# A change to a kernel

A Trainium2 kernel in Tile. Each change is traced through the code before it is run; then its result is given, and at the end why.

## The inputs

From the reference program:

~~~python
D_MODEL = 1024
BATCH = 1
SEQ = 1024
DEPTH = 1
ATTN_WIDTH = D_MODEL // 2
ATTN_HEAD_DIM = 64
N_ATTN_HEADS = ATTN_WIDTH // ATTN_HEAD_DIM
MLSTM_WIDTH = D_MODEL - ATTN_WIDTH
N_MLSTM_HEADS = 4
MLSTM_HEAD_DIM = MLSTM_WIDTH // N_MLSTM_HEADS
MLSTM_CHUNK = 64
CONV_WIDTH = 4
DILATED_PATTERNS = ((128, 1), (512, 4), (2048, 16))
ATTN_BLOCK = 128
ATTN_SCALE = ATTN_HEAD_DIM ** -0.5
D_FF = ((8 * D_MODEL // 3 + 255) // 256) * 256
N_MOD = 6
RMS_EPS = 1e-6
IN_SPLITS = (ATTN_WIDTH, ATTN_WIDTH, ATTN_WIDTH,
             MLSTM_WIDTH, MLSTM_WIDTH, MLSTM_WIDTH,
             MLSTM_WIDTH,
             N_MLSTM_HEADS, N_MLSTM_HEADS)
IN_COLS = sum(IN_SPLITS)
kernel_name = "hymba_dilated_attn_mlstm_adaln_block"
_drawn_inputs = setup_inputs
def setup_inputs(seed: int = 0) -> dict:
    key = jax.random.key(seed)
    ks = jax.random.split(key, 20)
    f32 = jnp.float32
    D = D_MODEL
    def nrm(k, shape, scale):
        return jax.random.normal(k, shape, f32) * scale
    b_ada = nrm(ks[15], (DEPTH, N_MOD * D), 0.02)
    gate_cols = jnp.zeros((N_MOD, D), f32).at[2].set(1.0).at[5].set(1.0).reshape(-1)
    b_ada = b_ada + gate_cols
    f_bias = jnp.linspace(3.0, 6.0, N_MLSTM_HEADS, dtype=f32)[None, :]
    return {
        "x": nrm(ks[0], (BATCH, SEQ, D), 1.0),
        "c": nrm(ks[1], (BATCH, D), 1.0),
        "g_mix": 1.0 + nrm(ks[2], (DEPTH, D), 0.02),
        "w_in": nrm(ks[3], (DEPTH, D, IN_COLS), D ** -0.5),
        "w_conv": nrm(ks[4], (DEPTH, CONV_WIDTH, 2 * MLSTM_WIDTH), CONV_WIDTH ** -0.5),
        "b_conv": nrm(ks[5], (DEPTH, 2 * MLSTM_WIDTH), 0.02),
        "b_igate": nrm(ks[6], (DEPTH, N_MLSTM_HEADS), 0.1),
        "b_fgate": f_bias + nrm(ks[7], (DEPTH, N_MLSTM_HEADS), 0.1),
        "q_norm_g": 1.0 + nrm(ks[8], (DEPTH, ATTN_HEAD_DIM), 0.02),
        "k_norm_g": 1.0 + nrm(ks[9], (DEPTH, ATTN_HEAD_DIM), 0.02),
        "mlstm_norm_g": 1.0 + nrm(ks[10], (DEPTH, MLSTM_WIDTH), 0.02),
        "w_out": nrm(ks[11], (DEPTH, D, D), D ** -0.5),
        "g_ffn": 1.0 + nrm(ks[12], (DEPTH, D), 0.02),
        "w_gate": nrm(ks[13], (DEPTH, D, D_FF), D ** -0.5),
        "w_up": nrm(ks[14], (DEPTH, D, D_FF), D ** -0.5),
        "w_down": nrm(ks[16], (DEPTH, D_FF, D), D_FF ** -0.5),
        "w_ada": nrm(ks[17], (DEPTH, D, N_MOD * D), 0.1 * D ** -0.5),
        "b_ada": b_ada,
    }
def setup_inputs(seed=0):
    import zlib
    import numpy as np
    out = dict(_drawn_inputs(seed))
    spreads = {}
    factors = {'g_mix': 4.175,
     'b_conv': 55.541,
     'b_igate': 200.0,
     'q_norm_g': 8.0,
     'k_norm_g': 8.0,
     'mlstm_norm_g': 18.813,
     'g_ffn': 4.129}
    for name, (base, spread) in spreads.items():
        noise = np.random.default_rng([zlib.crc32(name.encode()), seed]).standard_normal(out[name].shape)
        drawn = base * np.exp(spread * noise) if base else spread * noise
        out[name] = __import__('jax').numpy.asarray(drawn.astype(out[name].dtype))
    for name, factor in factors.items():
        out[name] = (out[name] * factor).astype(out[name].dtype)
    return out
~~~

## The kernel

This version passes the check below. Parts that the changes do not touch are left out, as marked.

~~~python
import math
from contextlib import ExitStack
import concourse.bass as bass
import concourse.tile as tile
from concourse import mybir
from concourse._compat import with_exitstack
from concourse.masks import make_identity
F32 = mybir.dt.float32
FR = mybir.dt.float32r
BF = mybir.dt.bfloat16
AF = mybir.ActivationFunctionType
OP = mybir.AluOpType
AX = mybir.AxisListType
P = 128
T = 1024
NT = T // P
D = 1024
ND = D // P
HALF = 512
DFF = 2816
NF = DFF // P
EPS = 1e-6
BIG = 1e30
SLAB = 1040
NSLAB = 39
NORM_ACT, POOL_SPLITS = 1, "c"
NS, NTH, AHEAD, DEPTH = 4, 3, 1, 1
LEAD, LATE, EARLY, PAUSE = 4, 2, 1, 6
NDVE, NPOOL, XLATE = (6,) * 8, (2,) * 8, 0
FETCH = "x0123 a0 x4567 w0 a1 w1 a234567"
LA, LB, LC = 3, 2, 6
L1, L1M, L2, L3 = 2.5, 1, 3, 1
LQ, LQ1, LQ2 = 0, 2, 4
WM, WA, WL, WQ, R2 = 180, 160, 42, 20, 0.8
GA = (0, 0, 2, 7, 10, 16, 20, 24)
PRE = 0
QSCALE = 64 ** -0.5
KSCALE = 128 ** -0.5
IN_GROUPS = ([("vm0", (5 * HALF,), 256), ("vm1", (5 * HALF + 256,), 264)]
             + [(f"c{j}", (3 * HALF + j * P,), P) for j in range(8)]
             + [(f"og{h}", (6 * HALF + h * P,), P) for h in range(4)]
             + [(f"qk{p}", (p * P, HALF + p * P), 256) for p in range(4)]
             + [(f"va{p}", (2 * HALF + p * 256,), 256) for p in range(2)])
PATTERNS = ((128, 1), (512, 4), (2048, 16))
@with_exitstack
def hymba_block(ctx, tc, x, vecs, gate_bias, w_in, w_out, w_gu, w_down, w_ada_m, w_ada, b_ada,
                mask_tab, causal_tab, onehot_tab, out, dbg=None):
    nc = tc.nc
    x, out, w_out, w_down = x[0], out[0], w_out[0], w_down[0]
    consts = ctx.enter_context(tc.tile_pool(name="consts", bufs=1))
    slabs = ctx.enter_context(tc.tile_pool(name="slabs", bufs=NSLAB))
    raws = ctx.enter_context(tc.tile_pool(name="raws", bufs=2))
    psum = ctx.enter_context(tc.tile_pool(name="psum", bufs=1, space=bass.MemoryType.PSUM))
    banks = {"g": 2, "s": 3, "t": 2, "v": 1}
    count = [0]
    lab = ['init']
    def slab(shape, dt=F32, p=P):
        count[0] += 1
        t = slabs.tile([p] + list(shape), dt, tag="slab", name=f"{lab[0]}_slab{count[0]}")
        return t
    def bank(tag, shape=(512,), p=P):
        count[0] += 1
        return psum.tile([p] + list(shape), F32, tag=tag, bufs=banks[tag], name=f"{lab[0]}_ps{tag}{count[0]}")
    def work(pool, tag, shape, dt=F32, bufs=1, p=P):
        count[0] += 1
        return pool.tile([p] + list(shape), dt, tag=tag, bufs=bufs, name=f"{lab[0]}_{tag}{count[0]}")
    def dump(name, ap):
        if dbg is not None and name in dbg:
            nc.sync.dma_start(dbg[name], ap)
    clock = [0.0]
    rate = {}
    def drive(*parts):
        live = [[n, g, c, 0.0] for n, g, c in parts]
        idle = 0
        while live:
            for it in sorted(live, key=lambda it: it[3] / it[2]):
                lab[0] = it[0]
                try:
                    got = next(it[1])
                except StopIteration:
                    live.remove(it)
                    break
                if got is not None:
                    it[3] += got * rate.get(it[0], 1)
                    clock[0] += got
                    idle = 0
                    break
            else:
                idle += 1
                clock[0] += 0.2
                assert idle < 200, "nothing can go on"
    def until(t):
        while clock[0] < t:
            yield None
    bg = []
    def tick(n=1):
        for _ in range(n):
            while bg:
                was = lab[0]
                lab[0] = "ada"
                try:
                    next(bg[0])
                    break
                except StopIteration:
                    bg.pop(0)
                finally:
                    lab[0] = was
    PS = {c: nc.gpsimd if c in POOL_SPLITS else nc.vector for c in "wcomv"}
    mm = nc.tensor.matmul
    def mm3(o, a, b, start, stop):
        mm(o, a[0], b[0], start=start, stop=False)
        mm(o, a[0], b[1], start=False, stop=False)
        mm(o, a[1], b[0], start=False, stop=stop)
    ident = consts.tile([P, P], F32, name="ident")
    make_identity(nc, ident)
    identb = consts.tile([P, P], BF, name="identb")
    make_identity(nc, identb)
    ones = consts.tile([P, P], F32, name="ones")
    nc.gpsimd.memset(ones, 1.0)
    mhalf = consts.tile([P, 1], F32, name="mhalf")
    nc.gpsimd.memset(mhalf, -0.5)
    def h_load(k):
        ada[k] = [slab([4, 2, P]) for _ in range(2)]
        for i in range(2):
            nc.sync.dma_start(ada[k][i], w_ada_m[k, :, i])
    def load_x(t):
        x_t[t] = slab([D])
        nc.sync.dma_start(x_t[t], x[t * P:(t + 1) * P, :])
    def load_vm0():
        i = len(wvm_raw)
        wvm_raw.append(raws.tile([P, 4, 256], F32, tag="raw", name=f"rawvm{i}"))
        nc.sync.dma_start(wvm_raw[i], w_in[:, i * 1024:i * 1024 + 1024].rearrange("p (k n) -> p k n", n=256))
# ... lines 133 to 137 left out
    fetch = {"x": lambda t: load_x(t), "a": lambda k: h_load(k), "w": lambda i: load_vm0()}
    for what in FETCH.split():
        for i in what[1:]:
            fetch[what[0]](int(i))
    gb_row = consts.tile([1, 8], F32, name="gb_row")
# ... lines 143 to 145 left out
    cols = consts.tile([P, P], F32, name="cols")
# ... lines 147 to 149 left out
    qg_c = consts.tile([P, 1], F32, name="qg_c")
    nc.vector.tensor_scalar(qg_c, cols[:, 116:117], -QSCALE, None, op0=OP.mult)
    kg_c = cols[:, 117:118]
    mgh_c = consts.tile([P, 4], F32, name="mgh_c")
    nc.vector.tensor_scalar(mgh_c, mg_c, 0.5, None, op0=OP.mult)
    sc1_m = consts.tile([P, ND], F32, name="sc1_m")
    nc.vector.tensor_scalar(sc1_m, b_ada_c[:, 8:16], 1.0, None, op0=OP.add)
    sc1_f = consts.tile([P, ND], F32, name="sc1_f")
    nc.vector.tensor_scalar(sc1_f, b_ada_c[:, 32:40], 1.0, None, op0=OP.add)
    th_c = consts.tile([P, ND], F32, name="th_c")
    nc.scalar.activation(th_c, c_c, AF.Tanh, scale=0.5)
    hc = consts.tile([P, ND], F32, name="hc")
    nc.vector.tensor_scalar(hc, c_c, 0.5, None, op0=OP.mult)
    cs = consts.tile([P, ND], F32, name="cs")
    nc.vector.scalar_tensor_tensor(cs, th_c, 1.0, hc, op0=OP.add, op1=OP.mult)
    def rstd(ssq, n, bufname):
        r = consts.tile([P, 1], F32, name=bufname)
        nc.gpsimd.tensor_scalar(r, ssq, 1.0 / n, EPS, op0=OP.mult, op1=OP.add)
        nc.gpsimd.tensor_tensor(r, r, mhalf, op=OP.pow)
        return r
    def row_norm(src, dst, tag):
        junk = work(spool, "junk", [D], bufs=2)
        ssq = consts.tile([P, 1], F32, name=f"ssq_{tag}")
        nc.scalar.activation(junk, src, AF.Square, accum_out=ssq)
        r = rstd(ssq, D, f"r_{tag}")
        nc.vector.tensor_scalar(dst, src, r, None, op0=OP.mult)
    spool_cm = tc.tile_pool(name='spool', bufs=1)
    spool = spool_cm.__enter__()
    def x_norm(hf):
        for t in range(4 * hf, 4 * hf + 4):
            row_norm(x_t[t], x_t[t], f"x{t}")
    def split(dst_h, dst_l, src, eng=None):
        nc.scalar.copy(dst_h, src)
        (eng or nc.vector).tensor_tensor(dst_l, src, dst_h.bitcast(F32), op=OP.subtract)
    def load_w(src, n, nk=ND, eng=None):
        per = min(nk, 1024 // n)
        raw = []
        def fetch(k0):
            kk = min(per, nk - k0)
            raw.append(raws.tile([P, kk, n], F32, tag="raw", name=f"{lab[0]}_raw{count[0]}_{k0}"))
            nc.sync.dma_start(raw[-1], src[:, k0 * n:(k0 + kk) * n].rearrange("p (k n) -> p k n", n=n))
        def finish():
            got = []
            for k0 in range(0, nk, per):
                if k0 // per >= len(raw):
                    fetch(k0)
                kk = min(per, nk - k0)
                h, l = slab([kk, n], FR), slab([kk, n], FR)
                split(h, l, raw[k0 // per], eng)
                got += [(h[:, j, :], l[:, j, :]) for j in range(kk)]
            return got
# ... lines 201 to 204 left out
    at = 0
# ... lines 206 to 208 left out
    def load_in(name, eng=None):
        at, n = w_in_at[name]
        return load_w(w_in[:, at:at + ND * n], n, eng=eng)
    hT = []
    mod = consts.tile([P, 2, ND], F32, name="mod")
    wvm = []
    lab[0] = 'start'
    def split_vm0():
        raw = wvm_raw[len(wvm) // 4]
        h, l = slab([4, 256], FR), slab([4, 256], FR)
        split(h, l, raw)
        wvm.extend((h[:, j, :], l[:, j, :]) for j in range(4))
    acc4 = [bank(tag, [2, 256]) for tag in ("g", "g", "s", "s")]
    def h_ada(k):
        acc = []
        for kt in range(NDVE[k] + NPOOL[k]):
            src = ada[k][kt // 4][:, kt % 4]
            c = cs[:, kt:kt + 1]
            if kt == 0:
                acc.append(work(spool, "a0", [2, P], bufs=4))
                nc.vector.tensor_scalar(acc[0], src, c, None, op0=OP.mult)
            elif kt < NDVE[k]:
                nc.vector.scalar_tensor_tensor(acc[0], src, c, acc[0], op0=OP.mult, op1=OP.add)
            else:
                nc.gpsimd.tensor_tensor(src, src, c[:, :, None].to_broadcast([P, 2, P]), op=OP.mult)
                if kt > NDVE[k]:
                    nc.gpsimd.tensor_tensor(src, src, acc[1], op=OP.add)
                    acc[1] = src
                else:
                    acc.append(src)
        part[k] = acc
    def h_mod(k):
        pm = bank("v", [2])
        for s in range(2):
            terms = [(ada[k][kt // 4][:, kt % 4, s, :], cs[:, kt:kt + 1]) for kt in range(NDVE[k] + NPOOL[k], ND)]
            terms += [(a[:, s, :], ones[:, 0:1]) for a in part[k]]
            for i, (u, c) in enumerate(terms):
                mm(pm[:, s:s + 1], u, c, start=i == 0, stop=i == len(terms) - 1)
        nc.vector.scalar_tensor_tensor(mod[:, 0, k:k + 1], pm[:, 0:1], sc1_m[:, k:k + 1], gmix_c[:, k:k + 1],
                                       op0=OP.add, op1=OP.mult)
        nc.vector.tensor_tensor(mod[:, 1, k:k + 1], pm[:, 1:2], b_ada_c[:, k:k + 1], op=OP.add)
    def h_t(k, hf):
        if len(hT) == k:
            hT.append([None, None])
        pt = bank("t", [4, P])
        for j in range(4):
            nc.tensor.transpose(pt[:, j, :], x_t[hf * 4 + j][:, k * P:(k + 1) * P], ident)
        hT[k][hf] = modulated(pt, mod, k, work(spool, "hw", [HALF], bufs=3))
    def modulated(pt, m, k, hw):
        nc.scalar.activation(hw, pt.rearrange("p a b -> p (a b)"), AF.Identity,
                             bias=m[:, 1, k:k + 1], scale=m[:, 0, k:k + 1])
        d = slab([2, HALF], FR)
        split(d[:, 0, :], d[:, 1, :], hw)
        return d
    def h_mm(k, hf):
        wh, wl = wvm[k]
        for t in range(4 * hf, 4 * hf + 4):
            st = [hT[k][t // 4][:, i, (t % 4) * P:(t % 4 + 1) * P] for i in range(2)]
            o = acc4[t // 2][:, t % 2, :]
            first, last = k == 0 and t % 2 == 0, k == ND - 1 and t % 2 == 1
            mm(o, st[0], wh, start=first, stop=False)
            mm(o, st[0], wl, start=False, stop=False)
            mm(o, st[1], wh, start=False, stop=last)
    part = {}
    first = []
    x_norm(0)
    h_ada(0)
    h_mod(0)
    if not XLATE:
        x_norm(1)
    split_vm0()
    h_ada(1)
    h_t(0, 0)
    if not XLATE:
        h_t(0, 1)
    for k in range(ND):
        if k + 2 < ND:
            h_ada(k + 2)
        if k + 1 < ND:
            h_mod(k + 1)
            h_t(k + 1, 0)
            if k >= XLATE:
                h_t(k + 1, 1)
        h_mm(k, 0)
        if k >= XLATE:
            h_mm(k, 1)
        if k + 1 == XLATE:
            x_norm(1)
            for i in range(k + 2):
                h_t(i, 1)
            for i in range(k + 1):
                h_mm(i, 1)
        if k == 1:
            split_vm0()
    vt = [[slab([4, 2, 130]) for _ in range(2)] for _ in range(2)]
    for hp in range(2):
        for hf in range(2):
            nc.gpsimd.memset(vt[hp][hf][:, :, :, 128:129], 1.0)
            nc.gpsimd.memset(vt[hp][hf][:, :, :, 129:130], 0.0)
    for b in range(4):
        nc.scalar.copy(vt[0][b // 2][:, 2 * (b % 2):2 * (b % 2) + 2, :, 0:128],
                       acc4[b].rearrange("p a (h d) -> p a h d", h=2))
    spool_cm.__exit__(None, None, None)
    def feat(w, hf):
        o = bank("g")
        for k in range(ND):
            mm3(o, w[k], [hT[k][hf][:, i, :] for i in range(2)], k == 0, k == ND - 1)
        return o
    def tok(o, w, t):
        for k in range(ND):
            mm3(o, [hT[k][t // 4][:, i, (t % 4) * P:(t % 4 + 1) * P] for i in range(2)], w[k], k == 0, k == ND - 1)
    def chain(items, early=False):
        n_all = len(items)
        fetched = {0: items[0][0]()}
        w = fetched[0]()
        if early and n_all > 1:
            fetched[1] = items[1][0]()
        for i, (_, n, body) in enumerate(items):
            after_this = i + 1 < n_all
            ready = None
            def prepare():
                if i + 1 not in fetched:
                    fetched[i + 1] = items[i + 1][0]()
                r = fetched[i + 1]()
                if early and i + 2 < n_all:
                    fetched[i + 2] = items[i + 2][0]()
                return r
            if early and after_this:
                ready = prepare()
            for j, cost in enumerate(body(w)):
                if after_this and i + 1 not in fetched and j >= n // LEAD:
                    fetched[i + 1] = items[i + 1][0]()
                if after_this and ready is None and j >= n - LATE:
                    ready = prepare()
                tick()
                yield cost
            if after_this:
                w = ready or prepare()
    gates = consts.tile([P, NT, 8], F32, name="gates")
    pg = bank("v", [8])
    mm(pg, ones[0:1, :], gb_row, start=True, stop=True)
    gbias = consts.tile([P, 8], F32, name="gbias")
    nc.vector.tensor_copy(gbias, pg)
    def vm1(w):
        for t in range(NT):
            o = bank("g", [264])
            tok(o, w, t)
            nc.scalar.copy(vt[1][t // 4][:, t % 4, :, 0:128], o[:, 0:256].rearrange("p (h d) -> p h d", h=2))
            nc.vector.tensor_tensor(gates[:, t, :], o[:, 256:264], gbias, op=OP.add)
            yield 2.7
    fl = lambda t: t.rearrange("p a b -> p (a b)")
    ml = {}
    def gate_seq(pool):
        small = lambda n, shape: consts.tile([P] + shape, F32, name=n)
# ... lines 363 to 379 left out
        for src, dst in ((gates, Aa), (lf, Bc)):
            for hf in range(2):
                pt = bank("t", [4, P], p=4)
                for j in range(4):
                    nc.tensor.transpose(pt[:, j, :], src[:, hf * 4 + j, 0:4], ident)
                nc.scalar.copy(dst[:, hf * 4:hf * 4 + 4, :], pt)
        yield 0.5
        M = slab([NT, P], p=4)
        zero = consts.tile([4, P], F32, name="zero")
# ... lines 389 to 391 left out
        RT = slab([NT, P])
# ... lines 393 to 395 left out
        Mp = consts.tile([4, NT + 1], F32, name="Mp")
# ... lines 397 to 405 left out
        nc.gpsimd.tensor_tensor(RT[96:100], Bc, M, op=OP.add)
        nM = slab([NT, P], FR, p=64)
        nc.gpsimd.memset(nM.bitcast(F32), 0.0)
        nc.vector.tensor_scalar(nM[0:4], M, -1.0, None, op0=OP.mult)
        nc.vector.scalar_tensor_tensor(nM[32:36], M, -1.0, nM[0:4].bitcast(F32), op0=OP.mult, op1=OP.subtract)
        dec = consts.tile([4, NT], F32, name="dec")
# ... lines 412 to 415 left out
        ohr = pool.tile([64, 4, P], FR, name="ohr")
        nc.vector.tensor_copy(ohr, oh)
        ca_f = consts.tile([P, P], F32, name="ca_f")
        nc.sync.dma_start(ca_f, causal_tab)
        ca_b = consts.tile([P, P], BF, name="ca_b")
        nc.vector.tensor_copy(ca_b, ca_f)
        pd = bank("v", [4, NT])
        for h in range(4):
            mm(pd[:, h, :], oh[0:4, h, :], dec, start=True, stop=True)
        decb = small("decb", [4, NT])
        nc.vector.tensor_copy(decb, pd)
        yield 0.3
        aT, wT, inT, eT = (small(n, [NT, 4]) for n in ("aT", "wT", "inT", "eT"))
        for hf in range(2):
            pt = bank("t", [4, P])
            for j in range(4):
                nc.tensor.transpose(pt[:, j, :], RT[:, hf * 4 + j, :], ident)
            sl = slice(hf * 4, hf * 4 + 4)
            nc.vector.tensor_copy(aT[:, sl, :], pt[:, :, 0:4])
            nc.scalar.activation(wT[:, sl, :], pt[:, :, 32:36], AF.Exp)
# ... lines 436 to 443 left out
    def ada_acc(sec, acc):
        for kt in range(ND):
            wa = slab([D])
            nc.sync.dma_start(wa, w_ada[0, kt * P:(kt + 1) * P, sec * D:(sec + 1) * D])
            if kt == 0:
                nc.vector.tensor_scalar(acc, wa, cs[:, 0:1], None, op0=OP.mult)
            else:
                nc.vector.scalar_tensor_tensor(acc, wa, cs[:, kt:kt + 1], acc, op0=OP.mult, op1=OP.add)
            yield
    gt = {}
    def pause(n):
        for _ in range(n):
            yield
    def ada_row(sec):
# ... lines 458 to 465 left out
        for hf in range(2):
            sl = slice(hf * HALF, hf * HALF + HALF)
            o = bank("v")
            mm(o, ones, acc[:, sl], start=True, stop=True)
            nc.scalar.copy(dst[:, sl], o)
    modf = consts.tile([P, 2, ND], F32, name="modf")
    def ada_cols():
        for i, sec in ((0, 4), (1, 3)):
# ... lines 474 to 478 left out
            for k in range(ND):
                mm(o[:, k:k + 1], acc[:, k * P:(k + 1) * P], ones[:, 0:1], start=True, stop=True)
            if i == 0:
                nc.vector.tensor_tensor(modf[:, 0, :], o, sc1_f, op=OP.add)
                nc.vector.tensor_tensor(modf[:, 0, :], modf[:, 0, :], gffn_c, op=OP.mult)
            else:
                nc.vector.tensor_tensor(modf[:, 1, :], o, b_ada_c[:, 24:32], op=OP.add)
    mix = [None] * ND
    def conv_body(pool, h, part):
        chunk = 4 * part + h
        def body(w):
# ... lines 490 to 495 left out
            for hf in range(2):
                o = feat(w, hf)
                o0 = hf * HALF
                nc.scalar.copy(cr[:, 3 + o0:3 + o0 + HALF], o)
                y = dst[hf][:, part, :]
                nc.scalar.activation(y, cr[:, o0 + 3:o0 + 3 + HALF], AF.Identity, bias=bconv_c[:, chunk:chunk + 1],
                                     scale=tap(3))
                for j in range(3):
                    nc.vector.scalar_tensor_tensor(y, cr[:, o0 + j:o0 + j + HALF], tap(j), y,
                                                   op0=OP.mult, op1=OP.add)
                th = work(pool, "cth", [HALF], bufs=2)
                nc.scalar.activation(th, y, AF.Tanh, scale=0.5)
                nc.vector.scalar_tensor_tensor(y, th, 1.0, y, op0=OP.add, op1=OP.mult)
                yield 5.2
        return lambda: load_in(f"c{chunk}", PS["c"]), 2, body
    def og_body(h):
        def body(w):
            sgm[h] = sg = slab([T])
            for hf in range(2):
                o = feat(w, hf)
                sl = slice(hf * HALF, hf * HALF + HALF)
                nc.scalar.activation(sg[:, sl], o, AF.Tanh, scale=0.5)
                nc.vector.tensor_scalar(sg[:, sl], sg[:, sl], 1.0, mgh_c[:, h:h + 1], op0=OP.add, op1=OP.mult)
                yield 5.2
        return lambda: load_in(f"og{h}", PS["c"]), 2, body
    qkm, sgm = {}, {}
    def m_items(pool, h):
        return [conv_body(pool, h, 0), conv_body(pool, h, 1), og_body(h)]
    def mlstm(pool, h):
        while h not in sgm or "eT" not in ml:
            yield None
        qk, sg = qkm[h], sgm[h]
        nM, ohr, ca_b, aT, wT, inT, eT, decb = (ml[n] for n in ("nM", "ohr", "ca_b", "aT", "wT", "inT", "eT", "decb"))
        state = None
        for hf in range(2):
            q = [qk[hf][:, 0, j * P:(j + 1) * P] for j in range(4)]
# ... lines 532 to 534 left out
            pdm = bank("s")
            sl = slice(hf * HALF, hf * HALF + HALF)
            mm(pdm, ohr[:, h, :], fl(nM)[:, sl], start=True, stop=False)
            mm(pdm, identb, ca_b[:, None, :].to_broadcast([P, 4, P]), start=False, stop=True)
            dt = work(pool, "dt", [4, P], bufs=2)
            for j in range(4):
                nc.scalar.activation(dt[:, j, :], pdm[:, j * P:(j + 1) * P], AF.Exp, bias=aT[:, c0 + j, h:h + 1])
            ps = bank("s", [4, P])
            for j in range(4):
                mm(ps[:, j, :], k[j], q[j], start=True, stop=True)
            sd = work(pool, "sd", [4, P], bufs=2)
            nc.vector.tensor_tensor(sd, ps, dt, op=OP.mult)
            pk = bank("t", [4, P])
            for j in range(4):
                nc.tensor.transpose(pk[:, j, :], k[j], ident)
            kt = work(pool, "kt", [4, P], bufs=2)
            nc.scalar.copy(kt, pk)
            wv = work(pool, "wv", [4, 130], bufs=2)
            nc.gpsimd.tensor_tensor(wv, v, wT[:, c0:c0 + 4, h:h + 1].to_broadcast([P, 4, 130]), op=OP.mult)
            yield 1.8
            yield from until(clock[0] + LA)
            num = work(pool, "num", [4, 130], bufs=2)
            for j2 in range(2):
                pu = bank("s", [2, 130])
                js = (2 * j2, 2 * j2 + 1)
                for i, j in enumerate(js):
                    if c0 + j < NT - 1:
                        mm(pu[:, i, :], kt[:, j, :], wv[:, j, :], start=True, stop=True)
                p1 = bank("s", [2, 130])
                for i, j in enumerate(js):
                    mm(p1[:, i, :], sd[:, j, :], v[:, j, :], start=True, stop=True)
                p2 = bank("v", [2, 130])
                an = work(pool, "an", [2, 130], bufs=2)
                yield 0.9
                yield from until(clock[0] + LB)
                for i, j in enumerate(js):
                    cc = c0 + j
                    if cc > 0:
                        mm(p2[:, i, :], q[j], state, start=True, stop=True)
                        nc.scalar.activation(an[:, i, :], p2[:, i, :], AF.Copy, scale=inT[:, cc, h:h + 1])
                    else:
                        nc.gpsimd.memset(an[:, i, :], 0.0)
                    if cc < NT - 1:
                        new = work(pool, "st", [130], bufs=3)
                        if cc == 0:
                            nc.vector.tensor_copy(new, pu[:, i, :])
                        else:
                            nc.vector.scalar_tensor_tensor(new, state, decb[:, h, cc:cc + 1], pu[:, i, :],
                                                           op0=OP.mult, op1=OP.add)
                        state = new
                nc.vector.tensor_tensor(num[:, 2 * j2:2 * j2 + 2, :], p1, an, op=OP.add)
                yield 0.4
            den, ssq, r2 = (work(pool, n, [4, 1], bufs=2) for n in ("den", "ssq", "r2"))
            nq = num[:, :, 128:129]
            nc.vector.scalar_tensor_tensor(den, nq, -1.0, nq, op0=OP.mult, op1=OP.max)
            nc.vector.tensor_tensor(den, den, eT[:, c0:c0 + 4, h:h + 1], op=OP.max)
            nc.vector.reciprocal(den, den)
            hn = work(pool, "hn", [4, P], bufs=2)
            for j in range(4):
                nc.scalar.activation(hn[:, j, :], num[:, j, 0:128], AF.Square, accum_out=ssq[:, j, :])
# ... lines 595 to 603 left out
    def mlstm_out():
        for _ in range(8):
            while not turned:
                yield None
            h, hf, hn, at = turned.pop(0)
            yield from until(at)
            sl = slice(hf * HALF, hf * HALF + HALF)
            if hf == 0:
                mix[4 + h] = slab([T])
            po = bank("t", [4, P])
            for j in range(4):
                nc.tensor.transpose(po[:, j, :], hn[:, j, :], ident)
            nc.vector.tensor_tensor(mix[4 + h][:, sl], fl(po), sgm[h][:, sl], op=OP.mult)
            yield 0.5
    raw_qk, raw_v, qkn, vhl = {}, {}, {}, {}
    def tok_body(name, raws_, key, hfs=(0, 1)):
        def body(w):
            for hf in hfs:
                raw = slab([4, 256])
                for b in range(2):
                    o = bank("g", [2, 256])
                    for i in range(2):
                        tok(o[:, i, :], w, hf * 4 + b * 2 + i)
                    nc.scalar.copy(raw[:, 2 * b:2 * b + 2, :], o)
                    if b:
                        raws_[key, hf] = raw
                    yield 5.2
        return lambda: load_in(name, PS["w"]), 2 * len(hfs), body
    def qk_norm(pool, p, hf):
        while (p, hf) not in raw_qk:
            yield None
        raw = raw_qk[p, hf]
        sq = slab([4, 256])
        nc.scalar.activation(sq, raw, AF.Square)
        yield 0.02
        yield from until(clock[0] + LQ1)
        ss = work(pool, "ss", [16], bufs=2)
        nc.vector.tensor_reduce(ss, sq.rearrange("p a (h d) -> p (a h) d", d=64), axis=AX.X, op=OP.add)
        nc.gpsimd.tensor_scalar(ss, ss, 1.0 / 64, EPS, op0=OP.mult, op1=OP.add)
        nc.gpsimd.tensor_tensor(ss, ss, mhalf.to_broadcast([P, 16]), op=OP.pow)
        yield 0.02
        yield from until(clock[0] + LQ2)
        rv = raw.rearrange("p a (h d) -> p (a h) d", d=64)
        nc.vector.tensor_tensor(rv, rv, ss[:, :, None].to_broadcast([P, 16, 64]), op=OP.mult)
        yield 0.05
        yield from until(clock[0] + LQ)
        out_ = []
        for i, g in enumerate((qg_c, kg_c)):
            dst = slab([2, HALF], FR)
            out_.append(dst)
            pt = bank("t", [4, P])
            for j in range(4):
                nc.tensor.transpose(pt[:, j, :], raw[:, j, i * P:(i + 1) * P], ident)
            pf = fl(pt)
            nc.scalar.activation(dst[:, 0, :], pf, AF.Copy, scale=g)
            nc.vector.scalar_tensor_tensor(dst[:, 1, :], pf, g, dst[:, 0, :].bitcast(F32),
                                           op0=OP.mult, op1=OP.subtract)
            yield 0.5
        qkn[p, hf] = tuple(out_)
    def v_split(pp, hf):
        while (pp, hf) not in raw_v:
            yield None
        vh, vl = slab([4, 256], FR), slab([4, 256], FR)
        split(vh, vl, raw_v[pp, hf], PS['v'])
        vhl[pp, hf] = (vh, vl)
        yield 0.05
    def attention(pool, units):
        flight, state, open_ = [], {}, {}
        def scores(p, m, e):
            q = qkn[p, m // 2][0]
            k = [qkn[p, i][1] for i in range(m // 2 + 1)]
            r = slice(e * 64, e * 64 + 64)
            probs = []
            both = work(pool, "s", [2, HALF], bufs=NS) if m < 2 else None
            for qt in (2 * m, 2 * m + 1):
                n = (qt + 1) * P
                s = both[:, qt % 2, :] if m < 2 else work(pool, "s", [T], bufs=NS)
                mins = work(pool, "mins", [2], bufs=6)
                qs = [q[r, i, (qt % 4) * P:(qt % 4 + 1) * P] for i in range(2)]
                for ch in range((n + 511) // 512):
                    w = min(512, n - ch * 512)
                    o = bank("s")
                    mm3(o[:, 0:w], qs, [k[ch][r, i, 0:w] for i in range(2)], True, True)
                    b0 = 896 - P * qt + ch * 512
                    nc.vector.tensor_tensor_reduce(s[:, ch * 512:ch * 512 + w], o[:, 0:w], btab[:, b0:b0 + w],
                                                   1.0, 3e38, OP.add, OP.min, mins[:, ch:ch + 1])
                if n > 512:
                    nc.vector.tensor_tensor(mins[:, 0:1], mins[:, 0:1], mins[:, 1:2], op=OP.min)
                z = work(pool, "z", [1], bufs=6)
                nc.scalar.activation(s[:, 0:n], s[:, 0:n], AF.Exp, bias=mins[:, 0:1], scale=-1.0, accum_out=z)
                nc.vector.reciprocal(z, z)
                if qt % 2 == NORM_ACT:
                    nc.scalar.activation(s[:, 0:n], s[:, 0:n], AF.Copy, scale=z)
                else:
                    nc.vector.tensor_scalar(s[:, 0:n], s[:, 0:n], z, None, op0=OP.mult)
                probs.append(s)
            return probs
        def turn(m, probs, j0):
            lastp = j0 == 2 * m
            blocks = [(j, i) for j in range(2) for i in range(2) if not (lastp and j and not i)]
            pt = bank("t", [4, P])
            for b, (j, i) in enumerate(blocks):
                nc.tensor.transpose(pt[:, b, :], probs[i][:, (j0 + j) * P:(j0 + j + 1) * P], ident)
            th = work(pool, "th", [HALF], FR, bufs=NTH)
            tl = work(pool, "tl", [HALF], FR, bufs=NTH)
            n = len(blocks) * P
            split(th[:, 0:n], tl[:, 0:n], fl(pt)[:, 0:n])
            return th, tl
        def value(p, m, e, j0, t, pv):
            v = [vhl[p // 2, i] for i in range(m // 2 + 1)]
            vc = slice((p % 2) * P, (p % 2) * P + P)
            for j in range(2):
                kb = j0 + j
                st = [v[kb // 4][i][:, kb % 4, vc] for i in range(2)]
                short = j0 == 2 * m and j
                mm3(pv[:, e, P if short else 0:256], st, [h[:, j * 256:j * 256 + (P if short else 256)] for h in t],
                    kb == 0, kb == 2 * m + 1)
        held, nxt = [0], [0]
        size = lambda u: 1 if units[u][1] < 2 else 2
        def ahead(u):
            while nxt[0] < len(units) and nxt[0] <= u + AHEAD and held[0] + size(nxt[0]) <= NS:
                p, m, e = units[nxt[0]]
                if (p, m // 2) not in qkn:
                    return
                state[nxt[0]] = scores(p, m, e)
                open_[nxt[0]] = clock[0]
                held[0] += size(nxt[0])
                nxt[0] += 1
                yield 0.62 * (m + 0.75)
        pending = []
        pv = [None]
        def finish_one():
            u, j0, t, at = pending.pop(0)
            p, m, e = units[u]
            yield from until(at + L2)
            if j0 == 0 and e == 0:
                yield from until(open_.get("pv", 0) + L3)
                pv[0] = bank("v", [2, 256])
            value(p, m, e, j0, t, pv[0])
            if j0 == 2 * m:
                units_done[0] += 1
                if e == 1:
                    if mix[p] is None:
                        mix[p] = slab([T])
                    for ee in range(2):
                        r = slice(ee * 64, ee * 64 + 64)
                        nc.scalar.copy(mix[p][r, m * 256:(m + 1) * 256], pv[0][r, ee, :])
                    open_["pv"] = clock[0]
                    if m % 2:
                        done.add((p, m // 2))
            yield 0.5 if j0 == 2 * m else 0.64
        for u, (p, m, e) in enumerate(units):
            for j0 in range(0, 2 * m + 1, 2):
                yield from ahead(u)
                while u not in state or (p // 2, m // 2) not in vhl:
                    if pending:
                        yield from finish_one()
                    else:
                        yield None
                    yield from ahead(u)
                yield from until(open_[u] + L1 + L1M * m)
                t = turn(m, state[u], j0)
                if j0 == 2 * m:
                    held[0] -= size(u)
                    del state[u]
                pending.append((u, j0, t, clock[0]))
                yield 0.43
                while len(pending) > DEPTH:
                    yield from finish_one()
        while pending:
            yield from finish_one()
    done = set()
    def when(n):
        while units_done[0] < n:
            yield None
    units_done = [0]
    xm = [None] * NT
    def w_out_load(ks):
        def load():
            raw = []
            for kk in ks:
                raw.append(raws.tile([P, D], F32, tag="raw", name=f"rawo{kk}"))
                nc.sync.dma_start(raw[-1], w_out[kk * P:(kk + 1) * P, :])
                nc.gpsimd.tensor_tensor(raw[-1], raw[-1], gt[2], op=OP.mult)
            def finish():
                ws = {}
                for kk, r in zip(ks, raw):
                    h, l = slab([D], FR), slab([D], FR)
                    split(h, l, r, PS['o'])
                    ws[kk] = (h, l)
                return ws
            return finish
        return load
    def mix_split(kk, hf):
        d = slab([2, HALF], FR)
        split(d[:, 0, :], d[:, 1, :], mix[kk][:, hf * HALF:(hf + 1) * HALF], PS['m'])
        return d
    def w_out_tiles(ks, ws, hf, first):
        mx = {kk: mix_split(kk, hf) for kk in ks}
        for t in range(4 * hf, 4 * hf + 4):
            if first:
                xm[t] = slab([D])
                nc.sync.dma_start(xm[t], x[t * P:(t + 1) * P, :])
            ts = slice((t % 4) * P, (t % 4) * P + P)
            for ch in range(2):
                sl = slice(ch * HALF, ch * HALF + HALF)
                o = bank("g")
                for kk in ks:
                    mm3(o, [mx[kk][:, i, ts] for i in range(2)], [ws[kk][i][:, sl] for i in range(2)],
                        kk == ks[0], kk == ks[-1])
                nc.vector.tensor_tensor(xm[t][:, sl], o, xm[t][:, sl], op=OP.add)
            yield t
    def need(n):
        while not all(v in done for v in n):
            yield None
    kept = {}
    def w_out_body(ks, hfs, first, wait):
        def body(ws):
            rate["mm"] = R2
            kept.update(ws)
            yield from need(wait)
            for hf in hfs:
                for _ in w_out_tiles(ks, ws, hf, first):
                    yield 1.3 * len(ks)
            if len(hfs) == 2:
                for k in ks:
                    del kept[k]
        return w_out_load(ks), 4 * len(hfs), body
    h2T = [[None] * 2 for _ in range(ND)]
    def normed(t):
        n = slab([D])
        ssq = consts.tile([P, 1], F32, name=f"ssq_m{t}")
        nc.scalar.activation(n, xm[t], AF.Square, accum_out=ssq)
        r = rstd(ssq, D, f"r_m{t}")
        nc.vector.tensor_scalar(n, xm[t], r, None, op0=OP.mult)
        return n
    def h2_half(hf, xn):
        for k in range(ND):
            pt = bank("t", [4, P])
            for j in range(4):
                nc.tensor.transpose(pt[:, j, :], xn[j][:, k * P:(k + 1) * P], ident)
            h2T[k][hf] = modulated(pt, modf, k, slab([HALF]))
            yield 0.45
    def last_out(ks, ws, hf, wait, filler=()):
        yield from need(wait)
        xn = []
        for t in w_out_tiles(ks, ws, hf, False):
            xn.append(normed(t))
            yield 1.3 * len(ks)
        for g in filler:
            yield from g
        yield from h2_half(hf, xn)
    prods, wgu = {}, {}
    def gate_up(f, hf):
        res = []
        for i, tag in enumerate("gs"):
            o = bank(tag)
            for k in range(ND):
                mm3(o, wgu[f][i][k], [h2T[k][hf][:, j, :] for j in range(2)], k == 0, k == ND - 1)
            res.append(o)
            yield 5.2
        sp = slab([2, HALF])
        nc.scalar.activation(sp[:, 0, :], res[0], AF.Silu)
        nc.vector.tensor_tensor(sp[:, 1, :], res[1], sp[:, 0, :], op=OP.mult)
        prods[f, hf] = d = slab([2, HALF], FR)
        split(d[:, 0, :], d[:, 1, :], sp[:, 1, :])
    def load_gu(f):
        wgu[f] = [load_w(w_gu[f, :, i], P)() for i in range(2)]
    def load_down(pool, fs):
        wd = []
        for f in fs:
            raw = raws.tile([P, D], F32, tag="raw", name=f"rawd{f}")
            nc.sync.dma_start(raw, w_down[f * P:(f + 1) * P, :])
            nc.gpsimd.tensor_tensor(raw, raw, gt[5], op=OP.mult)
            h, l = work(pool, "wd", [D], FR, bufs=4), work(pool, "wd", [D], FR, bufs=4)
            split(h, l, raw)
            wd.append((h, l))
        return wd
    def down(fs, wd, final):
        for t in range(NT):
            for hf in range(2):
                sl = slice(hf * HALF, hf * HALF + HALF)
                o = bank("ttv"[(2 * t + hf) % 3])
                for i, f in enumerate(fs):
                    pt = prods[f, t // 4]
                    ts = slice((t % 4) * P, (t % 4 + 1) * P)
                    mm3(o, (pt[:, 0, ts], pt[:, 1, ts]), (wd[i][0][:, sl], wd[i][1][:, sl]),
                        i == 0, i == len(fs) - 1)
                nc.vector.tensor_tensor(xm[t][:, sl], o, xm[t][:, sl], op=OP.add)
                if final:
                    nc.sync.dma_start(out[t * P:(t + 1) * P, sl], xm[t][:, sl])
    def run(label, gen):
        lab[0] = label
        for _ in gen:
            pass
    def after(*gens):
        for g in gens:
            yield from g
    def rest(ws):
        for _ in w_out_tiles([6, 7], ws, 1, False):
            yield 2.6
    def tail():
        ws = w_out_load([2, 3])()()
        kept.update(ws)
        w67 = {k: kept.pop(k) for k in (6, 7)}
        yield from last_out([2, 3], ws, 0, ((2, 0), (3, 0)), (rest(w67),))
        for f in range(PRE):
            load_gu(f)
            yield from gate_up(f, 0)
        load_gu(PRE)
        all4 = [0, 1, 2, 3]
        yield from last_out(all4, {k: kept.pop(k) for k in all4}, 1, tuple((p, 1) for p in range(4)),
                            (gate_up(PRE, 0),))
    with tc.tile_pool(name="mwork", bufs=1) as pool:
        drive(("vm2", chain([(lambda: load_in("vm1"), 8, vm1)]), 21))
        bg.append(ada_cols())
        items = [it for h in range(4) for it in m_items(pool, h)]
        items += [tok_body("qk0", raw_qk, 0), tok_body("va0", raw_v, 0)]
        drive(("min", chain(items, EARLY), 165),
              ("ml", after(gate_seq(pool), *[mlstm(pool, h) for h in range(4)]), WL), ("mo", mlstm_out(), 4))
    tick(99)
    dump("hm", mix[5])
    with tc.tile_pool(name="awork", bufs=1) as pool:
        btab = pool.tile([P, T], F32, name="btab")
# ... lines 928 to 931 left out
        early = [tok_body(n, d, i, (hf,)) for hf in range(2)
                 for n, d, i in (("qk1", raw_qk, 1), ("qk2", raw_qk, 2), ("va1", raw_v, 1), ("qk3", raw_qk, 3))]
        items = early + [w_out_body([4, 5], (0, 1), True, ()), w_out_body([6, 7], (0,), False, ()),
                         w_out_body([0, 1], (0,), False, ((0, 0), (1, 0)))]
# ... lines 936 to 939 left out
        att = [attention(pool, [(p, 2 * hf + m, e) for hf in range(2) for p in range(4) for m in range(2) for e in range(2)])]
        drive(("mm", after(chain(items), tail()), WM), ("at", after(*att), WA), ("qn", after(*pre), WQ))
        tick(99)
    with tc.tile_pool(name="fwork", bufs=1) as pool:
        for f in range(NF):
            if (f, 0) not in prods:
                run("gu", gate_up(f, 0))
            if f + 1 < NF and f + 1 not in wgu:
                lab[0] = "gu"
                load_gu(f + 1)
# ... lines 950 to 953 left out
            elif f:
                run("dn", down((f - 2, f - 1), wd, False) or ())
        run("dn", down((NF - 2, NF - 1), wd, True) or ())
_OUTS = [((1, T, D), 'float32')]
def _tables():
    import numpy as np
    d = np.arange(P)[:, None] + 896 - np.arange(T)[None, :]
    mult = sum(((d >= 0) & (d <= win) & (d % dil == 0)).astype(np.int64) for win, dil in PATTERNS)
    tab = np.where(mult > 0, -np.log(np.maximum(mult, 1)), BIG).astype(np.float32)
    s = np.arange(P)
    causal = np.where(s[:, None] > s[None, :], -BIG, 0.0).astype(np.float32)
    onehot = np.zeros((64, 4, P), np.float32)
    for h in range(4):
        onehot[[h, 32 + h], h] = 1.0
    return {"mask_tab": tab, "causal_tab": causal, "onehot_tab": onehot}
def _layout(a):
# ... lines 970 to 972 left out
    at = 0
# ... lines 974 to 978 left out
    def tiles(w, n):
        k, m = w.shape
        return np.ascontiguousarray(w.reshape(k // P, P, m // n, n).transpose(2, 1, 0, 3)).reshape(m // n, P, -1)
    w_in = a["w_in"][0]
    groups = []
    for name, starts, n in IN_GROUPS:
        m = n if len(starts) == 1 else n // len(starts)
        if name == "vm1":
            w = np.concatenate([w_in[:, starts[0]:starts[0] + 256], w_in[:, 7 * HALF:]], axis=1)
# ... lines 988 to 998 left out
def kernel(**inputs):
# ... lines 1000 to 1007 left out
    for name, a in named.items():
        arrays[f"in_{name}_dram"] = a
        args.append(nc.dram_tensor(f"in_{name}_dram", a.shape, _mybir.dt.from_np(a.dtype), kind="ExternalInput").ap())
    for i, (shape, dtype) in enumerate(_OUTS):
        dt = _mybir.dt.from_np(_np.dtype(dtype))
        args.append(nc.dram_tensor(f"out_{i}_dram", shape, dt, kind="ExternalOutput").ap())
# ... lines 1014 to 1019 left out
~~~

## The check

Each version is built for the chip and then run in the instruction-level simulator with its race detector on. The run must end, and the outputs must be finite and agree with the reference within bounds. A version can fail by a data race, a semaphore race, a deadlock, NaN or inf, wrong values, a read of memory that it has not written, or a refusal by the build. The simulator fills memory that was never written with NaN and refuses most reads of bytes that still belong to an earlier tile. Tile gives a tile its slot at its first write; tiles of one tag take their slots in the order in which the code first writes them, while other ready work may be reordered; a deadlock over slots is found when the kernel is built.

## Change 1, to the kernel above

~~~diff
--- before.py
+++ after.py
@@ -26,8 +26,8 @@
 NORM_ACT, POOL_SPLITS = 1, "c"
 NS, NTH, AHEAD, DEPTH = 4, 3, 1, 1
 LEAD, LATE, EARLY, PAUSE = 4, 2, 1, 6
-NDVE, NPOOL, XLATE = (6,) * 8, (2,) * 8, 0
-FETCH = "x0123 a0 x4567 w0 a1 w1 a234567"
+NDVE, NPOOL, XLATE = (6,) * 8, (2,) * 8, 1
+FETCH = "x01 a0 x23 w0 a1 x4567 w1 a234567"
 LA, LB, LC = 3, 2, 6
 L1, L1M, L2, L3 = 2.5, 1, 3, 1
 LQ, LQ1, LQ2 = 0, 2, 4
@@ -270,7 +270,6 @@
             mm(o, st[0], wl, start=False, stop=False)
             mm(o, st[1], wh, start=False, stop=last)
     part = {}
-    first = []
     x_norm(0)
     h_ada(0)
     h_mod(0)
@@ -663,9 +662,11 @@
     def v_split(pp, hf):
         while (pp, hf) not in raw_v:
             yield None
-        vh, vl = slab([4, 256], FR), slab([4, 256], FR)
-        split(vh, vl, raw_v[pp, hf], PS['v'])
-        vhl[pp, hf] = (vh, vl)
+        raw = raw_v[pp, hf].rearrange("p a (h d) -> p a h d", d=64)
+        for i in range(2):
+            v = slab([4, 2, P], FR)
+            split(v[:, :, :, 0:64], v[:, :, :, 64:128], raw[:, :, 2 * i:2 * i + 2, :], PS['v'])
+            vhl[2 * pp + i, hf] = v
         yield 0.05
     def attention(pool, units):
         flight, state, open_ = [], {}, {}
@@ -710,14 +711,14 @@
             split(th[:, 0:n], tl[:, 0:n], fl(pt)[:, 0:n])
             return th, tl
         def value(p, m, e, j0, t, pv):
-            v = [vhl[p // 2, i] for i in range(m // 2 + 1)]
-            vc = slice((p % 2) * P, (p % 2) * P + P)
+            v = [vhl[p, i] for i in range(m // 2 + 1)]
             for j in range(2):
                 kb = j0 + j
-                st = [v[kb // 4][i][:, kb % 4, vc] for i in range(2)]
                 short = j0 == 2 * m and j
-                mm3(pv[:, e, P if short else 0:256], st, [h[:, j * 256:j * 256 + (P if short else 256)] for h in t],
-                    kb == 0, kb == 2 * m + 1)
+                for i, h in enumerate(t):
+                    mm(pv[:, e, P if short else 0:256], v[kb // 4][:, kb % 4, e, :],
+                       h[:, j * 256:j * 256 + (P if short else 256)],
+                       start=kb == 0 and i == 0, stop=kb == 2 * m + 1 and i == 1)
         held, nxt = [0], [0]
         size = lambda u: 1 if units[u][1] < 2 else 2
         def ahead(u):
@@ -746,16 +747,16 @@
                     if mix[p] is None:
                         mix[p] = slab([T])
                     for ee in range(2):
-                        r = slice(ee * 64, ee * 64 + 64)
-                        nc.scalar.copy(mix[p][r, m * 256:(m + 1) * 256], pv[0][r, ee, :])
+                        nc.vector.tensor_tensor(mix[p][ee * 64:ee * 64 + 64, m * 256:(m + 1) * 256],
+                                                pv[0][0:64, ee, :], pv[0][64:128, ee, :], op=OP.add)
                     open_["pv"] = clock[0]
                     if m % 2:
                         done.add((p, m // 2))
-            yield 0.5 if j0 == 2 * m else 0.64
+            yield 0.33 if j0 == 2 * m else 0.43
         for u, (p, m, e) in enumerate(units):
             for j0 in range(0, 2 * m + 1, 2):
                 yield from ahead(u)
-                while u not in state or (p // 2, m // 2) not in vhl:
+                while u not in state or (p, m // 2) not in vhl:
                     if pending:
                         yield from finish_one()
                     else:
~~~

### Trace

1. The diff in order.
 - `XLATE` goes 0 to 1 and `FETCH` is reordered. This touches the order of x, ada and raw loads (tags `slab`, `raw`) and the opening loop.
 - `first = []` is removed.
 - `v_split` writes two slabs `[4, 2, P]` under keys `(2 * pp + i, hf)`, with hi in columns 0:64 and lo in 64:128.
 - `value` issues two matmuls per key block into `pv`, not three.
 - The evacuation of `pv` (tag `v`, one bank) becomes a VectorE add of two PSUM halves into `mix[p]`.
 - Two yields change, and the wait key becomes `(p, m // 2)`.

2. `FETCH`. The tokens `x01 a0 x23 w0 a1 x4567 w1 a234567` still name x 0..7, a 0..7 and two w.
 - `load_vm0` takes its index from `len(wvm_raw)`, so raw 0 comes before raw 1, and two raws fit `bufs=2`.
 - First writes of `slab` are 8 for x and 16 for ada, with `rows` ahead of them 25 of 39, so no DMA in this list waits for a slot. The order is harmless.

3. `XLATE = 1`, run by hand.
 - Before the loop: `x_norm(0)`, `h_ada(0)`, `h_mod(0)`, `split_vm0()`, `h_ada(1)`, `h_t(0, 0)`.
 - k=0: `h_ada(2)`, `h_mod(1)`, `h_t(1, 0)`, `h_mm(0, 0)`. The test `k + 1 == XLATE` then holds, so `x_norm(1)`, `h_t(0, 1)`, `h_t(1, 1)` and `h_mm(0, 1)` follow.
 - k=1: `h_t(2, 0)`, `h_t(2, 1)`, both `h_mm(1, ..)`, then the second `split_vm0()`.
 - k=7: no `h_t`, both `h_mm(7, ..)`.
 - Is any half of `hT` read before it is written? `h_mm(0, 1)` reads `hT[0][1]`, made two calls earlier, and x 4..7 are normalised before their first transpose. `wvm[4]` is first read at k=4, after the split at k=1. No such read exists.

4. The accumulators in that order. `first` is true for k=0 and even t. `h_mm(0, 0)` opens `acc4[0]` and `acc4[1]`; `h_mm(0, 1)` opens `acc4[2]` and `acc4[3]`. Each bank gets its one start before any other write, and the odd t lands on cleared bits. Every bank closes at k=7 with odd t. The later start in half 1 clears other banks only.

5. Slab slots in the opening. After 25 loads, `rows` among them, come 2 (split), 2 (`h_t(0,0)`, `h_t(1,0)`), 2 for half 1, then k=1 gives 2 plus 2, making 35. k=2 makes 37 and k=3 makes 39. At k=4 the 40th first write needs a freed slot, and the ada slabs of k=0 had their last read in `h_mod(0)`, which waits on none of the later slabs. No cycle forms. The removed outer `first` is shadowed in `h_mm` by its own assignment and in `w_out_tiles` by a parameter; no printed line reads it.

6. `v_split`. `raw_v` is `[P, 4, 256]`, viewed as 4 tiles, 4 heads, 64. For i=0, heads 0 and 1; for i=1, heads 2 and 3.
 - Each `v` holds 4*2*128*4 = 4096 bytes, below the 4160 of the `vt` slabs in the same tag.
 - `nc.scalar.copy` writes columns 0:64 for both heads. The subtract, on VectorE because `POOL_SPLITS` is "c", writes 64:128. Together they cover all 128 columns, so the stationary operand is fully written.
 - Two slabs per call is the old count, so slot pressure does not grow.
 - Keys for pp=0,1 and i=0,1 give p=0..3, which `(p, m // 2) not in vhl` tests. Left-out lines start these generators; their arguments are not visible.

7. `value`, with numbers.
 - For p=1, e=1, pair i=1 holds raw heads 2 and 3, so e=1 is columns 192:256. The old `vc` was 128:256 with result rows 64:128, the same head.
 - m=0: kb=0 takes i=0 with start on 0:256, then i=1 accumulates; kb=1 is short, with columns 128:256 and moving 256:384, and stops at i=1. `turn` put blocks (0,0), (0,1), (1,1) there, so 256:384 is query tile 1.
 - m=3, middle kb=4: `v[1]`, tile 0, no start. Last kb=7: short, stop.
 - Rows 0:64 hold hi*(th+tl) and rows 64:128 hold lo*(th+tl), so the two halves must be added to get the output.

8. Does the start for e=1 damage e=0? It clears the bank's bits, not its data. The pending list is first in first out, so e=0 has stopped by then and nothing adds to it afterwards. The finished columns survive.

9. The evacuation: `nc.vector.tensor_tensor(mix[p][ee * 64:...], pv[0][0:64, ee, :], pv[0][64:128, ee, :], op=OP.add)`.
 - Shapes are 64 by 256 on all three operands, and the output is in SBUF at partition 0 or 64.
 - Both inputs are PSUM tensors, since `pv[0]` comes from `bank("v", [2, 256])`. Is that legal? The Trainium skill's page PSUM — Partial Sum Buffer says a VectorE instruction may take at most one tensor input from PSUM, and that the chip reads a second one as zeros without an error.
 - Neither is a pointer scalar, and the exempt match/find pairs do not apply. The operand pair breaks the rule.

10. The neighbouring adds in printed code. In `mlstm`, `p2` first goes to SBUF as `an` through an ACTIVATE and only then is `p1` added to it. In `gate_up`, `res[0]` goes through Silu to SBUF before the multiply with `res[1]`. `scalar_tensor_tensor` on `pu` takes `state` from SBUF. Each has a single PSUM tensor, so the new line is the first printed one with two. It is emitted for all four p, four m and both ee: 32 instructions, independent of schedule.

11. Consequence if it were let through: the lo half would read as zero, leaving hi*(th+tl). That is finite and off by the rounding of v to float32r, a small error. It would be wrong values only if the bound is tight.

12. Ordering of the new read: the matmuls into `pv` precede it as tracked writers of the same tile, and the next `bank("v")` waits for its release. No race appears.

13. Weighing. The opening reorder, the slabs, the keys and the accumulation flags all close. One fault remains, certain on every schedule: a VectorE add with both tensor inputs in PSUM. It is an operand combination the hardware rules do not allow, and it is met when the instruction is built, before any value is compared. The forecast is a refusal at build. Quietly wrong values, or a pass should nothing enforce the rule, are the alternatives.

Verdict before the run: the build refuses it (chance of passing: 27 in 100).

### Result

The version was refused by the build.

~~~text
AssertionError: tensor_tensor: in0 and in1 cannot both be in PSUM; an instruction reads at most one non-scalar input from PSUM (copy one to SBUF first)
  line 79, in drive: got = next(it[1])
  line 902, in after: yield from g
  line 773, in attention: yield from finish_one()
  line 750, in finish_one: nc.vector.tensor_tensor(mix[p][ee * 64:ee * 64 + 64, m * 256:(m + 1) * 256],
~~~

## Trying a fix

Step 9 of the trace found this fault. The message's in0 and in1 are `pv[0][0:64, ee, :]` and `pv[0][64:128, ee, :]`, both from `bank("v", [2, 256])`, in the line-750 add. One half has to pass through SBUF first.

~~~diff
--- before.py
+++ after.py
@@ -748,6 +748,9 @@
                         mix[p] = slab([T])
                     for ee in range(2):
-                        nc.vector.tensor_tensor(mix[p][ee * 64:ee * 64 + 64, m * 256:(m + 1) * 256],
-                                                pv[0][0:64, ee, :], pv[0][64:128, ee, :], op=OP.add)
+                        r = slice(ee * 64, ee * 64 + 64)
+                        other = slice(64 - ee * 64, 128 - ee * 64)
+                        mo = mix[p][r, m * 256:(m + 1) * 256]
+                        nc.scalar.copy(mo, pv[0][other, ee, :])
+                        nc.vector.tensor_tensor(mo, pv[0][r, ee, :], mo, op=OP.add)
                     open_["pv"] = clock[0]
                     if m % 2:
~~~

The copy puts one half in the destination rows of `mix[p]`; the add then reads one PSUM and one SBUF tensor, both starting at partition `ee * 64`. No tile is added, and Tile orders the copy, the in-place add and the release of `pv`. The copy crosses from one group of 64 partitions to the other. The main risk is hidden: the changed yields reorder first writes after the first evacuation, where a slot deadlock over the 39 slabs could still show. A pass is likelier. Chance of passing: 80 in 100.

The patched version passed the check.

The pass confirms that one SBUF input satisfies the rule and that the hidden slot deadlock the forecast feared does not occur; the patched version was not run on a chip. For the check the patch cures the fault and keeps the new layout. It gives up the evacuation by a single VectorE add per `ee`: a ScalarE copy now precedes each add.

## Why change 1 failed

The deciding rule is that a VectorE instruction takes at most one tensor input from PSUM. The builder asserts it as the call is made, and the PSUM page of the Trainium skill states it. The old kernel evacuated with `nc.scalar.copy`, one PSUM input each, and had no halves to add, because all products of one output row accumulated on the same partition.

On a chip. The build refuses this version, so no program exists and nothing reaches a chip.

The trace in hindsight. The forecast was right. Step 9 decided it, with step 10 showing that the other printed adds and multiplies it names take at most one PSUM tensor.

Step 10 counts the emitted work correctly: 4 values of p, 4 of m and 2 of ee give 32 instructions.

Step 5's slot count recounts as 25, 27, 29, 31, 35, 37, 39, then the 40th first write at k=4. Its sentence on the ada slabs of k=0 is exact for the second one only: `h_mod(0)` reads that slab through `part[0]`, while the first has its last read in `h_ada(0)`. That read comes earlier still, so the conclusion stands.

Step 11 weighed wrong values in case the rule went unenforced; the refusal settles that doubt. The patched version keeps the new opening order, the `v_split` layout and the two-matmul `value`, so its pass supports steps 2 to 8 for the check. Step 6 left the arguments of the unseen `v_split` calls open.

To carry over. When a change gives a VectorE instruction two tensor inputs, such as two parts of one accumulator bank, check where each lives: apart from the match/find pairs that the PSUM page exempts, at most one may be in PSUM, whichever bank or partitions they use. The other has to reach SBUF first, by a copy or by an instruction that already produces it there. A pointer scalar does not count.
